# A change to a kernel

A Trainium2 kernel in raw Bass. Each change is traced through the code before it is run; then its result is given, and at the end why.

## The inputs

From the reference program:

~~~python
D_MODEL = 1024
BATCH = 1
SEQ = 512
DEPTH = 1
HEAD_DIM = 64
A_Q_HEADS = 8
A_KV_HEADS = 2
A_GROUP = A_Q_HEADS // A_KV_HEADS
B_HEADS = 4
B_V_DIM = 2 * HEAD_DIM
A_WIDTH = A_Q_HEADS * HEAD_DIM
B_WIDTH = B_HEADS * B_V_DIM
GRID_W = 64
ROPE_THETA = 10000.0
Q_BLOCK = 128
EPS = 1e-6
LN_EPS = 1e-5
PEER_HEADS = 8
PEER_N_KEYS = 128
PEER_N_EXPERTS = PEER_N_KEYS * PEER_N_KEYS
PEER_QUERY_DIM = 256
PEER_HALF = PEER_QUERY_DIM // 2
PEER_TOPK = 16
PEER_TOKEN_BLOCK = 128
DN_ALPHA = (2.0 * DEPTH) ** 0.25
DN_BETA = (8.0 * DEPTH) ** -0.25
COLS_A_Q = A_Q_HEADS * HEAD_DIM
COLS_A_KV = A_KV_HEADS * HEAD_DIM
COLS_B_QK = B_HEADS * 2 * HEAD_DIM
COLS_B_V = B_HEADS * B_V_DIM
COLS_GATES = 2 * D_MODEL
IN_COLS = COLS_A_Q + 2 * COLS_A_KV + 2 * COLS_B_QK + COLS_B_V + COLS_GATES
SPLIT_1 = COLS_A_Q
SPLIT_2 = SPLIT_1 + COLS_A_KV
SPLIT_3 = SPLIT_2 + COLS_A_KV
SPLIT_4 = SPLIT_3 + COLS_B_QK
SPLIT_5 = SPLIT_4 + COLS_B_QK
SPLIT_6 = SPLIT_5 + COLS_B_V
def setup_inputs(seed: int = 0) -> dict:
    key = jax.random.key(seed)
    ks = jax.random.split(key, 21)
    L, D = DEPTH, D_MODEL
    def nrm(k, shape, scale):
        return jax.random.normal(k, shape, jnp.float32) * scale
    return {
        'x': nrm(ks[0], (BATCH, SEQ, D), 1.0),
        'w_in': nrm(ks[1], (L, D, IN_COLS), D ** -0.5),
        'b_gate': nrm(ks[2], (L, COLS_GATES), 0.01),
        'q_norm_a': 1.0 + nrm(ks[3], (L, HEAD_DIM), 0.02),
        'k_norm_a': 1.0 + nrm(ks[4], (L, HEAD_DIM), 0.02),
        'lambda_q1': nrm(ks[5], (L, HEAD_DIM), 0.1),
        'lambda_k1': nrm(ks[6], (L, HEAD_DIM), 0.1),
        'lambda_q2': nrm(ks[7], (L, HEAD_DIM), 0.1),
        'lambda_k2': nrm(ks[8], (L, HEAD_DIM), 0.1),
        'subln_b': 1.0 + nrm(ks[9], (L, B_V_DIM), 0.02),
        'w_proj_a': nrm(ks[10], (L, A_WIDTH, D), A_WIDTH ** -0.5 * DN_BETA),
        'w_proj_b': nrm(ks[11], (L, B_WIDTH, D), B_WIDTH ** -0.5 * DN_BETA),
        'w_out': nrm(ks[12], (L, D, D), D ** -0.5 * DN_BETA),
        'ln1_g': 1.0 + nrm(ks[13], (L, D), 0.02),
        'ln1_b': nrm(ks[14], (L, D), 0.01),
        'w_query': nrm(ks[15], (L, D, PEER_HEADS * PEER_QUERY_DIM), D ** -0.5),
        'sub_keys': nrm(ks[16], (L, PEER_HEADS, 2, PEER_N_KEYS, PEER_HALF), PEER_HALF ** -0.5),
        'u_table': nrm(ks[17], (L, PEER_N_EXPERTS, D), D ** -0.5),
        'v_table': nrm(ks[18], (L, PEER_N_EXPERTS, D), DN_BETA),
        'ln2_g': 1.0 + nrm(ks[19], (L, D), 0.02),
        'ln2_b': nrm(ks[20], (L, D), 0.01),
    }
def setup_inputs(seed=0):
    import zlib
    import numpy as np
    out = dict(_drawn_inputs(seed))
    spreads = {}
    factors = {'b_gate': 8.0,
     'q_norm_a': 8.0,
     'k_norm_a': 8.0,
     'lambda_q1': 8.0,
     'lambda_k2': 2.803,
     'subln_b': 3.821,
     'ln2_g': 2.834,
     'ln2_b': 5.898}
    for name, (base, spread) in spreads.items():
        noise = np.random.default_rng([zlib.crc32(name.encode()), seed]).standard_normal(out[name].shape)
        drawn = base * np.exp(spread * noise) if base else spread * noise
        out[name] = __import__('jax').numpy.asarray(drawn.astype(out[name].dtype))
    for name, factor in factors.items():
        out[name] = (out[name] * factor).astype(out[name].dtype)
    return out
~~~

## The kernel

This version passes the check below. Parts that the changes do not touch are left out, as marked.

~~~python
from contextlib import ExitStack
import numpy as np
import concourse.bass as bass
from concourse import mybir
F32 = mybir.dt.float32
U32 = mybir.dt.uint32
I32 = mybir.dt.int32
ALU = mybir.AluOpType
ACT = mybir.ActivationFunctionType
AX = mybir.AxisListType
ds = bass.ds
P = 128
T, D = 512, 1024
NB = T // P
KD = D // P
HD = 64
AH, BH = 8, 4
NS_A, NS_B = AH, 2 * BH
NSM = NS_A + NS_B
UNITS = AH + BH
KA, KB, VA, VB, QA, QB, GT, COLS = 0, 128, 640, 768, 1280, 1792, 2304, 4352
# ... lines 22 to 28 stand in the diff
HI = 2 * HEADS
SLOTS = HEADS * TOPK
RING = 8
BATCH = 4
GROUPS = SLOTS // RING
BPG = RING // BATCH
# ... lines 35 to 39 left out
W_BUFS = 3
GATE_W, BRANCH_W, OUT_W, LN1_W, QUERY_W, N_W = 0, 1, 5, 9, 10, 18
assert N_W % W_BUFS == 0
DVE_STEPS = 183
# ... lines 44 to 60 stand in the diff
        def sb(name, shape, dt=F32):
            return ctx.enter_context(nc.sbuf_tensor(name, shape, dt))
        def sem(name):
            return ctx.enter_context(nc.semaphore(name))
        bank = [ctx.enter_context(nc.psum_tensor(f"bank{i}", [P, 512], F32)) for i in range(8)]
        ring = sb("ring", [P, RING * 2 * D])
        proj = sb("proj", [P, NB * COLS])
# ... lines 68 to 70 left out
        h_new = sb("h_new", [P, D])
        h_cur = sb("h_cur", [P, D])
        diag = sb("diag", [P, RING // 2, P])
        y_dve = sb("y_dve", [P, D])
        ident = sb("ident", [P, P])
        zeros = sb("zeros", [P, P])
        rope = sb("rope", [P, 4, NB * HD])
        gains = sb("gains", [P, 2, HD])
        subln = sb("subln", [P, 2 * HD])
        iota16 = sb("iota16", [P, TOPK])
        lam_e = sb("lam_e", [P, 4])
        neg_lam = sb("neg_lam", [P, 1])
        ss = sb("ss", [P, 8])
        root = sb("root", [P, 8])
# ... lines 85 to 99 left out
        idx_cur = sb("idx_cur", [P, SLOTS], I32)
        idx_slot = sb("idx_slot", [P, RING], I32)
        gate_new = sb("gate_new", [P, SLOTS])
        gate_cur = sb("gate_cur", [P, SLOTS])
        dots = sb("dots", [P, RING])
        gelu = sb("gelu", [P, RING])
        wts = sb("wts", [P, RING])
        def uv(k):
            return ring[:, k * 2 * D:(k + 1) * 2 * D]
        xT = ring[:, 0:KD * T].rearrange("p (b k t) -> p b k t", b=NB, k=KD)
        wi_flat = [ring[:, KD * T + i * KD * CW:KD * T + (i + 1) * KD * CW] for i in range(WI_BUFS)]
        wi = [piece.rearrange("p (k c) -> p k c", k=KD) for piece in wi_flat]
# ... lines 112 to 117 stand in the diff
            if n % W_BUFS < 2:
                return wbuf[:, n % W_BUFS, c:c + width]
            return proj[:, c // 512 * COLS + c % 512:c // 512 * COLS + c % 512 + width]
# ... lines 121 to 130 left out
        cand = W(2, 2048).rearrange("p (h n) -> p h n", h=HEADS)
        eq1 = W(4, 2048).rearrange("p (k a) -> p k a", a=TOPK)
        eq2 = W(0, 2048).rearrange("p (k a) -> p k a", a=TOPK)
# ... lines 134 to 139 left out
        wi_landed = [sem(f"wi_landed{i}") for i in range(WI_BUFS)]
        tiles_ready = sem("tiles_ready")
        tiles_by_act = sem("tiles_by_act")
        tiles_by_dve = sem("tiles_by_dve")
# ... lines 144 to 146 left out
        late_tiles_copied = sem("late_tiles_copied")
        key_meansq_ready = sem("key_meansq_ready")
        key_roots_ready = sem("key_roots_ready")
# ... lines 150 to 152 left out
        lam_dots_ready = sem("lam_dots_ready")
        lam_exp_ready = sem("lam_exp_ready")
# ... lines 155 to 188 left out
        s_ready = sem("s_ready")
        cv_shifted = sem("cv_shifted")
        gate_exp_ready = sem("gate_exp_ready")
# ... lines 192 to 205 stand in the diff
        fin_step = sem("fin_step")
        begin_step = sem("begin_step")
        out_ready = sem("out_ready")
# ... lines 209 to 214 left out
        class Steps:
            def __init__(self, eng, semaphore, base):
                self.eng, self.sem, self.base, self.n = eng, semaphore, base, 0
            def did(self, ins):
                ins.then_inc(self.sem, 1)
# ... lines 220 to 222 left out
            def pass_wait(self):
                self.wait()
                self.eng.sem_inc(waits_passed, 1)
            def alone(self, ins):
                self.did(ins)
                self.wait()
# ... lines 229 to 241 stand in the diff
                sp.dma_start(wi_flat[p % WI_BUFS], win_d[p * P:(p + 1) * P, :]).then_inc(wi_landed[p % WI_BUFS], 16)
            for tb in range(NB):
                sp.dma_start(ring[:, tb * D:(tb + 1) * D], xT_d[tb]).then_inc(xT_landed[tb], 16)
                if tb == 0:
# ... lines 246 to 248 left out
            sp.dma_start(ident[:], ident_d).then_inc(consts_landed, 16)
            sp.dma_start(rope[:], rope_d).then_inc(consts_landed, 16)
            sp.dma_start(gains[:].rearrange("p a d -> p (a d)"), gains_d.to_broadcast([P, 2 * HD])).then_inc(consts_landed, 16)
            sp.dma_start(subln[:], subln_d.to_broadcast([P, 2 * HD])).then_inc(consts_landed, 16)
            sp.dma_start(iota16[:], iota_d.to_broadcast([P, TOPK])).then_inc(consts_landed, 16)
            sp.dma_start(W(5, 4 * HD), lam_d.to_broadcast([P, 4 * HD])).then_inc(consts_landed, 16)
            for p in range(3, NCH):
                if p >= WI_BUFS:
                    q = p - WI_BUFS
                    sp.wait_ge(tiles_ready, (q + 1) * NB if q < KV_CH else KV_CH * NB + q - KV_CH + 1)
# ... lines 259 to 271 left out
            def stream(b, before):
                for n in range(N_W):
# ... lines 274 to 283 left out
                    if n >= W_BUFS:
                        semaphore, per_block, count = release[n - W_BUFS]
                        sp.wait_ge(semaphore, b * per_block + count)
                    elif before[n] is not None:
                        sp.wait_ge(*before[n])
                    landed = w_landed[n % W_BUFS]
                    if n == GATE_W:
                        sp.dma_start(wbuf[:, 0, :], bgate_d.to_broadcast([P, 2 * D])).then_inc(landed, 16)
                    elif n == LN1_W:
                        sp.dma_start(wbuf[:, 0, :], ln1_d.to_broadcast([P, 2 * D])).then_inc(landed, 16)
# ... lines 294 to 301 left out
            sp.sem_inc(out_stored, 16)
# ... lines 303 to 306 left out
            for j in range(2):
                sp.wait_ge(query_ready, 6 + j)
                sp.dma_start(wbuf[:, j, :], win_d[(KV_CH + j) * P:(KV_CH + j + 1) * P, :]).then_inc(late_landed[j], 16)
            with sp.Fori(1, LATE_GROUPS) as it:
                for j in range(2):
                    sp.wait_ge(late_tiles_ready, (it * 2 + j - 1) * LATE)
                    sp.dma_start(wbuf[:, j, :], win_d[ds((it * 2 + KV_CH + j) * P, P), :]).then_inc(late_landed[j], 16)
            def round_(b, before):
                stream(b, before)
                sp.wait_ge(chosen, b + 1)
                sp.dma_start(ln2, ln2_d.to_broadcast([P, 2 * D])).then_inc(ln2_landed, 16)
# ... lines 318 to 324 left out
        def _(pool):
            nc.gpsimd.memset(zeros[:], 0.0).then_inc(zeros_set, 1)
            pool.wait_ge(tiles_ready, KV_CH * NB + QG_CH)
            def begin(c):
                pool.wait_ge(chosen, c + 1)
                pool.sem_inc(waits_passed, 1)
                nc.gpsimd.tensor_copy(idx_cur[:], idx_new[:]).then_inc(idx_taken, 1)
                pool.wait_ge(idx_taken, c + 1)
# ... lines 333 to 339 stand in the diff
                        pool.wait_ge(idx_staged, G * (RING // BATCH) + k // BATCH + 1)
                    pool.sem_inc(waits_passed, 1)
                    nc.gpsimd.indirect_dma_start(
                        out=uv(k), out_offset=None, in_=uv_d,
                        in_offset=bass.IndirectOffsetOnAxis(ap=idx_slot[:, k:k + 1], axis=0)).then_inc(uv_landed[k], 16)
            with pool.Fori(0, NB) as c:
                begin(c)
                with pool.Fori(0, GROUPS) as g:
                    group(c * GROUPS + g, g)
# ... lines 349 to 358 stand in the diff
                                  bank[p % 2 * 4 + tb][:, 0:CW]).then_inc(tiles_by_dve, 1)
            setup = Steps(dve, setup_step, 0)
            def rope_tables(kind, b):
                return rope[:, 2 * kind, ds(b * HD, HD)], rope[:, 2 * kind + 1, ds(b * HD, HD)]
            def rotate(steps, out, x, tmp, n, kind, b, last):
# ... lines 364 to 371 left out
                for side in range(2):
                    if kind == 0:
                        o_ap = t4[:, :, side, :].rearrange("p (n a) d -> p n a d", a=2)
                        x_ap = x4[:, :, 1 - side, :].rearrange("p (n a) d -> p n a d", a=2)
                        s_ap = s4[:, :, side, :].unsqueeze(1).to_broadcast([P, n, 2, half])
                    else:
                        o_ap, x_ap = t4[:, :, side, :], x4[:, :, 1 - side, :]
                        s_ap = s4[:, 0, side, :].unsqueeze(1).to_broadcast([P, n, half])
                    steps.did(v.tensor_tensor(o_ap, x_ap, s_ap, ALU.mult))
                hx = "p (n d) -> p n d"
                steps.alone(v.tensor_tensor(out.rearrange(hx, n=n), x.rearrange(hx, n=n),
                                            cos.unsqueeze(1).to_broadcast([P, n, HD]), ALU.mult))
                ins = v.tensor_tensor(out, out, tmp, ALU.add)
                if last is None:
# ... lines 386 to 393 stand in the diff
            ka = proj[:].rearrange("p (b c) -> p b c", b=NB)[:, :, KA:KA + 2 * HD]
            setup.alone(v.tensor_tensor(sq.rearrange("p (b c) -> p b c", b=NB), ka, ka, ALU.mult))
            setup.alone(v.tensor_reduce(ss[:], sq.rearrange("p (n d) -> p n d", d=HD), AX.X, ALU.add))
            v.tensor_scalar(ss[:], ss[:], 1.0 / HD, EPS, ALU.mult, ALU.add).then_inc(key_meansq_ready, 1)
            lam = W(5, 4 * HD).rearrange("p (a d) -> p a d", a=4)
            lam_prod = work[:, 5120 + 4 * HD:5120 + 6 * HD].rearrange("p (a d) -> p a d", a=2)
            for a in range(2):
                setup.did(v.tensor_tensor(lam_prod[:, a, :], lam[:, 2 * a, :], lam[:, 2 * a + 1, :], ALU.mult))
            setup.wait()
            v.tensor_reduce(lam_e[:, 0:2], lam_prod, AX.X, ALU.add).then_inc(lam_dots_ready, 1)
            setup.did(v.tensor_scalar(subln[:], subln[:], 1.0 - LAMBDA_INIT, None, ALU.mult))
            dve.wait_ge(lam_exp_ready, 1)
            setup.alone(v.tensor_tensor(neg_lam[:], lam_e[:, 3:4], lam_e[:, 2:3], ALU.subtract))
            setup.alone(v.tensor_scalar(neg_lam[:], neg_lam[:], -LAMBDA_INIT, None, ALU.add))
            dve.wait_ge(key_roots_ready, 1)
# ... lines 409 to 421 left out
            def root_of(steps, b, which, src, n, scale, eps):
                v.tensor_scalar(ss[:, 0:n], src, scale, eps, ALU.mult, ALU.add).then_inc(meansq_ready, 1)
# ... lines 424 to 442 left out
            def attend(b, step):
# ... lines 444 to 450 left out
                if AH <= u < UNITS:
# ... lines 452 to 457 left out
                    v.scalar_tensor_tensor(probs[m0 % 4], probs[m1 % 4], rs_inv[:, m1:m1 + 1], probs[m0 % 4],
                                           ALU.mult, ALU.add).then_inc(combined_ready, 1)
                u = step - 3
                if 0 <= u < AH:
                    dve.wait_ge(probs_ready, b * NSM + u + 1)
                    steps.alone(v.reciprocal(rs_inv[:, u:u + 1], rsum[:, u:u + 1]))
                    dve.wait_ge(o_ready, b * UNITS + u + 1)
                    v.tensor_scalar(yab[:, u * HD:(u + 1) * HD], bank[6 + u % 2][:, 0:HD],
                                    rs_inv[:, u:u + 1], None, ALU.mult).then_inc(o_taken, 1)
                elif AH <= u < UNITS:
                    dve.wait_ge(o_ready, b * UNITS + u + 1)
# ... lines 469 to 486 stand in the diff
                    else:
                        dve.wait_ge(out_stored, b * 16)
                    q = proj[:, ds(b * COLS + QA, 512)]
                    sq, qy, tmp = W(2, 512), W(3, 512), W(4, 512)
                    hx = "p (n d) -> p n d"
                    steps.alone(v.tensor_tensor(sq, q, q, ALU.mult))
                    steps.alone(v.tensor_reduce(ss[:], sq.rearrange(hx, n=AH), AX.X, ALU.add))
                    root_of(steps, b, 0, ss[:], AH, 1.0 / HD, EPS)
                    steps.alone(v.tensor_tensor(qy.rearrange(hx, n=AH), q.rearrange(hx, n=AH),
                                                rinv[:].unsqueeze(2).to_broadcast([P, AH, HD]), ALU.mult))
                    steps.alone(v.tensor_tensor(qy.rearrange(hx, n=AH), qy.rearrange(hx, n=AH),
# ... lines 498 to 502 left out
                elif name == "subln":
# ... lines 504 to 512 left out
                    v.tensor_tensor(yb.rearrange(hx, n=BH), yb.rearrange(hx, n=BH),
                                    subln[:].unsqueeze(1).to_broadcast([P, BH, 2 * HD]), ALU.mult).then_inc(y_ready, 1)
                elif name == "merge":
                    dve.wait_ge(gates_ready, 2 * b + 2)
                    for n in range(2):
# ... lines 518 to 524 left out
                        v.tensor_tensor(m, m, t, ALU.add).then_inc(merged_ready, 1)
                elif name == "ln1":
# ... lines 527 to 539 left out
                    v.tensor_tensor(h_new[:], h_new[:], wbuf[:, 0, D:2 * D], ALU.add).then_inc(h_ready, 1)
                elif name.startswith("top"):
                    n = int(name[-1])
                    dve.wait_ge(s_ready, 4 * b + n + 1)
                    dve.sem_inc(waits_passed, 1)
# ... lines 545 to 558 left out
                elif name == "choose0":
                    steps.wait()
                    steps.alone(v.tensor_copy(gsum[:], cv[:, :, 0]))
                    v.tensor_tensor(cv[:], cv[:], gsum[:].unsqueeze(2).to_broadcast([P, HEADS, TOPK]),
# ... lines 563 to 565 left out
                    paf, pbf = small[2], small[3]
                    sif = work[:, 2048 + 8 * SLOTS:2048 + 10 * SLOTS].rearrange("p (h i k) -> p h i k", h=HEADS, i=2)
                    steps.did(v.tensor_scalar(pa, cif, 4, None, ALU.logical_shift_right))
                    steps.did(v.tensor_scalar(pb, cif, TOPK - 1, None, ALU.bitwise_and))
# ... lines 570 to 585 stand in the diff
                    steps.did(v.tensor_tensor(gate_new[:].rearrange("p (h k) -> p h k", h=HEADS), cv[:],
                                              gsum[:].unsqueeze(2).to_broadcast([P, HEADS, TOPK]), ALU.mult))
                    if not isinstance(b, int) or b > 0:
# ... lines 589 to 595 stand in the diff
                for k in ks:
                    dve.wait_ge(uv_landed[k], (G + 1) * 16)
                    u = uv(k)[:, 0:D]
                    ins = v.tensor_tensor_reduce(out=u, in0=u, in1=h_cur[:], scale=1.0, scalar=0.0, op0=ALU.mult,
                                                 op1=ALU.add, accum_out=dots[:, k:k + 1])
                ins.then_inc(dots_ready, 1)
                steps = Steps(dve, gather_step, B)
                dve.wait_ge(gelu_ready, B + 1)
# ... lines 604 to 616 stand in the diff
                steps.did(v.memset(y_dve[:], 0.0))
                steps.did(v.tensor_copy(gate_cur[:], gate_new[:]))
                steps.alone(v.tensor_copy(h_cur[:], h_new[:]))
# ... lines 620 to 626 stand in the diff
                steps.wait()
                v.tensor_tensor(y_out, y_out, y_dve[:], ALU.add).then_inc(y_free, 1)
                dve.wait_ge(y_free, c + 2)
                return steps
            def finish(c, steps):
# ... lines 632 to 634 left out
                steps.alone(v.bn_aggr(fmv[:], fstats[:]))
                v.tensor_scalar(fmv[:, 1:2], fmv[:, 1:2], LN_EPS, None, ALU.add).then_inc(var_ready, 1)
                dve.wait_ge(froot_ready, c + 1)
                steps.alone(v.reciprocal(froot[:], froot[:]))
                steps.alone(v.tensor_scalar(y_out, y_out, fmv[:, 0:1], froot[:, 0:1], ALU.subtract, ALU.mult))
                dve.wait_ge(ln2_landed, 16 * (NB - 1) if isinstance(c, int) and c == NB - 1 else (c + 1) * 16)
# ... lines 641 to 647 stand in the diff
                steps = add_up(b - 1)
                begin(b)
# ... lines 650 to 685 stand in the diff
                a.activation(kT[:, t * T:(t + 1) * T], bank[2 + t][:], ACT.Copy).then_inc(kT_ready, 1)
            def take_root(b, which, n):
                act.wait_ge(meansq_ready, 3 * b + which + 1)
                a.activation(root[:, 0:n], ss[:, 0:n], ACT.Sqrt).then_inc(roots_ready, 1)
            def two_tiles(b, asked, done, dst, scale=1.0):
                for n in range(2):
                    act.wait_ge(asked, 2 * b + n + 1)
                    a.activation(dst[:, 4 * n:4 * n + 4, :].rearrange("p t q -> p (t q)"), bank[2 + n][:],
                                 ACT.Copy, scale=scale).then_inc(done, 1)
            def attend(b, step):
                u = step - 2
                if 0 <= u < UNITS:
                    act.wait_ge(pT_tiles_ready, b * UNITS + u + 1)
                    a.activation(pT[u % 2], bank[4 + u % 2][:], ACT.Copy).then_inc(pT_ready, 1)
                if step < UNITS:
                    for m in softmaxes(step):
                        act.wait_ge(negmax_ready, b * NSM + m + 1)
                        a.activation(probs[m % 4], bank[2 + m % 2][:], ACT.Exp, bias=negmax[:, m:m + 1],
                                     accum_out=rsum[:, m:m + 1]).then_inc(probs_ready, 1)
            def stages(name, b):
                if name == "sigmoid":
                    for n in range(2):
                        act.wait_ge(gate_logits_ready, 2 * b + n + 1)
                        g = proj[:, ds(b * COLS + GT + n * D, D)]
                        a.activation(g, g, ACT.Sigmoid).then_inc(gates_ready, 1)
                elif name == "rope":
# ... lines 712 to 717 stand in the diff
                    take_root(b, 1, BH)
                elif name == "y_copy":
                    two_tiles(b, y_tiles_ready, yT_ready, yT)
                elif name == "m_copy":
                    two_tiles(b, m_tiles_ready, mT_ready, mT)
                elif name == "ln1":
                    take_root(b, 2, 1)
                elif name == "h_copy":
                    two_tiles(b, h_tiles_ready, hT_ready, hT)
                elif name.startswith("qq_copy"):
                    n = int(name[-1])
                    act.wait_ge(query_ready, 8 * b + 2 * n + 2)
                    a.activation(qqT[:, 4 * n:4 * n + 4, :].rearrange("p t q -> p (t q)"), bank[4 + n][:],
                                 ACT.Copy).then_inc(qqT_ready, 1)
                elif name.startswith("s_copy"):
                    n = int(name[-1])
# ... lines 734 to 757 stand in the diff
                in_order(stages, batch, b)
# ... lines 759 to 790 stand in the diff
                    ins = t_.transpose(bank[2 + t][:, kb * P:(kb + 1) * P],
                                       krot[:, kb * 640 + t * P:kb * 640 + (t + 1) * P], ident[:])
                ins.then_inc(key_tiles_ready, 1)
# ... lines 794 to 796 left out
            def two_tiles(src, done):
                for n in range(2):
                    for j in range(4):
                        ins = t_.transpose(bank[2 + n][:, j * P:(j + 1) * P], src[:, (4 * n + j) * P:(4 * n + j + 1) * P],
                                           ident[:])
                    ins.then_inc(done, 1)
# ... lines 803 to 815 left out
            def attend(b, step):
# ... lines 817 to 821 left out
                if 0 <= u < UNITS:
# ... lines 823 to 827 left out
                    for j in range(NB):
                        ins = t_.transpose(bank[4 + u % 2][:, j * P:(j + 1) * P], pu[:, j * P:(j + 1) * P], ident[:])
                    ins.then_inc(pT_tiles_ready, 1)
                w = step - 2
                if 0 <= w < UNITS:
# ... lines 833 to 836 left out
                    for kc in range(NB):
                        c0 = kc * COLS + (VA + (w // 4) * HD if w < AH else VB + (w - AH) * 2 * HD)
                        ins = t_.matmul(bank[6 + w % 2][:, 0:width], pT[w % 2][:, kc * P:(kc + 1) * P],
                                        proj[:, c0:c0 + width], start=(kc == 0), stop=(kc == NB - 1))
                    ins.then_inc(o_ready, 1)
            def stages(name, b):
                if name == "q_tiles":
                    pe.wait_ge(q_roped, 2 * b + 2)
# ... lines 845 to 850 stand in the diff
                    pe.wait_ge(y_ready, b + 1)
                    two_tiles(yab, y_tiles_ready)
                elif name == "branches":
                    pe.wait_ge(yT_ready, 2 * b + 2)
                    for n in range(4):
                        landed(b, BRANCH_W + n)
                        for k in range(4):
                            ins = t_.matmul(bank[4 + n][:], yT[:, 4 * (n % 2) + k, :],
                                            weights(BRANCH_W + n, k, 512),
                                            start=(k == 0), stop=(k == 3))
                        ins.then_inc(branch_ready, 1)
                elif name == "m_tiles":
                    pe.wait_ge(merged_ready, 2 * b + 2)
                    two_tiles(merged, m_tiles_ready)
                elif name == "outproj":
                    pe.wait_ge(mT_ready, 2 * b + 2)
                    for n in range(4):
                        landed(b, OUT_W + n)
                        for k in range(KD):
                            ins = t_.matmul(bank[4 + n // 2][:, n % 2 * 256:n % 2 * 256 + 256], mT[:, k, :],
                                            weights(OUT_W + n, k, 256),
                                            start=(k == 0), stop=(k == KD - 1))
                        ins.then_inc(outproj_ready, 1)
                elif name == "h_tiles":
                    pe.wait_ge(h_ready, b + 1)
                    two_tiles(h_new, h_tiles_ready)
                elif name.startswith("query"):
                    pe.wait_ge(hT_ready, 2 * b + 2)
                    for q in range(2 * int(name[-1]), 2 * int(name[-1]) + 2):
                        landed(b, QUERY_W + q)
                        for j in range(2):
                            ct = 2 * q + j
                            for k in range(KD):
                                ins = t_.matmul(bank[4 + ct // 4][:, ct % 4 * P:ct % 4 * P + P],
                                                weights(QUERY_W + q, k * 2 + j, P),
                                                hT[:, k, :], start=(k == 0), stop=(k == KD - 1))
                        ins.then_inc(query_ready, 1)
                elif name.startswith("keys"):
# ... lines 889 to 893 left out
                    for j in range(4):
                        ins = t_.matmul(bank[2 + n % 2][:, j * P:(j + 1) * P], qqT[:, 4 * n + j, :],
                                        sub_keys[n % 2][:, j * P:(j + 1) * P], start=True, stop=True)
                    ins.then_inc(keyscores_ready, 1)
            def clear(c):
# ... lines 899 to 916 stand in the diff
            with pe.Fori(0, LATE_GROUPS) as g:
                for j in range(2):
                    pe.wait_ge(late_landed[j], g * 16 + 16)
                    w = wbuf[:, j, :].rearrange("p (k c) -> p k c", k=KD)
                    for tb in range(1, NB):
                        pe.wait_ge(late_tiles_copied, (g * 2 + j) * LATE + tb)
                        for k in range(KD):
# ... lines 924 to 937 stand in the diff
        ang = pos.astype(np.float32)[:, None] * freqs[None, :]
        cos, sin = np.cos(ang), np.sin(ang)
        return np.concatenate([cos, cos], 1), np.concatenate([-sin, sin], 1)
# ... lines 941 to 984 left out
~~~

## The check

Each version is built for the chip and then run in the instruction-level simulator with its race detector on. The run must end, and the outputs must be finite and agree with the reference within bounds. A version can fail by a data race, a semaphore race, a deadlock, NaN or inf, wrong values, a read of memory that it has not written, or a refusal by the build. The simulator fills memory that was never written with NaN and refuses most reads of bytes that still belong to an earlier tile.

## Change 1, to the kernel above

~~~diff
--- before.py
+++ after.py
@@ -22,7 +22,10 @@
 CW = 256
 NCH = COLS // CW
 KV_CH = QA // CW
-QG_CH = NCH - KV_CH
+Q_CH = (GT - QA) // CW
+G_CH = NCH - KV_CH - Q_CH
+QG_CH = Q_CH + G_CH
+K_CH = -(-VA // CW)
 WI_BUFS = 6
 LATE = NB - 1
 HEADS, NK, TOPK = 8, 128, 16
@@ -44,17 +47,27 @@
 BEGIN_STEPS = 3
 FIN_STEPS = 8
 A_STEPS = UNITS + 3
-ORDER = (["G", "gates", "rope", "G", "q_tiles", "G", "q_copy", "sigmoid"]
-         + [x for u in range(A_STEPS) for x in ([f"attend{u}"] + (["G"] if u % 2 else []))]
-         + ["subln", "G", "y_tiles", "y_copy", "G", "branches", "G", "merge", "G", "m_tiles", "m_copy", "outproj",
-            "G", "G", "ln1", "G", "h_tiles", "h_copy", "query0", "G", "qq_copy0", "keys0", "query1", "G", "s_copy0",
-            "qq_copy1", "keys1", "top0", "query2", "G", "s_copy1", "qq_copy2", "keys2", "G", "top1", "query3", "G",
-            "s_copy2", "qq_copy3", "keys3", "G", "top2", "G", "s_copy3", "G", "top3", "cand",
-            "G", "best0", "G", "best1", "G", "choose0", "G", "choose1"])
+SELECT = ["h_tiles", "h_copy", "query0", "G2", "qq_copy0", "keys0", "query1", "G2", "s_copy0",
+          "qq_copy1", "keys1", "top0", "query2", "G2", "s_copy1", "qq_copy2", "keys2", "G2", "top1", "query3", "G2",
+          "s_copy2", "qq_copy3", "keys3", "G2", "top2", "G1", "s_copy3", "G1", "top3", "cand",
+          "G0", "best0", "G0", "best1", "G0", "choose0", "G0", "choose1", "G0", "choose2"]
+ORDER = (["G2", "rope", "G2", "q_tiles", "gates", "G2", "q_copy", "sigmoid"]
+         + [x for u in range(A_STEPS) for x in ([f"attend{u}"] + (["G1"] if u % 2 else []))]
+         + ["subln", "G2", "y_tiles", "y_copy", "G2", "branches", "G2", "merge", "G2", "m_tiles", "m_copy", "outproj",
+            "G2", "G2", "ln1", "G2"] + SELECT)
 BATCHES = SLOTS // BATCH
-assert ORDER.count("G") <= BATCHES
-ORDER += ["G"] * (BATCHES - ORDER.count("G"))
+def is_batch(name):
+    return name[0] == "G"
+places = [name for name in ORDER if is_batch(name)]
+assert len(places) <= BATCHES, len(places)
+ORDER += ["G2"] * (BATCHES - len(places))
+FIRST_ORDER = (["rope", "q_tiles", "q_copy"]
+               + [x for u in range(A_STEPS) for x in ([f"attend{u}"] + ([f"gate_tile{u}"] if u < G_CH else [])
+                                                      + ([f"gate_copy{u - 1}"] if 0 < u <= G_CH else []))]
+               + ["subln", "y_tiles", "y_copy", "gates", "sigmoid", "branches", "merge", "m_tiles", "m_copy", "outproj",
+                  "ln1"] + [name for name in SELECT if not is_batch(name)])
 LATE_GROUPS = QG_CH // 2
+LATE_BY_DVE, LAST_BY_DVE = 3, 2
 def build(nc, x_d, xT_d, win_d, wch_d, bgate_d, ln1_d, ln2_d, gains_d, subln_d, lam_d, rope_d, ident_d, iota_d,
           uv_d, out_d):
     with ExitStack() as ctx:
@@ -112,6 +125,8 @@
         def W(i, n=1024):
             return work[:, i * 1024:i * 1024 + n]
         xT_late = W(0, LATE * D).rearrange("p (b k t) -> p b k t", b=LATE, k=KD)
+        diags = ([diag[:, i, :] for i in range(RING // 2)]
+                 + [proj[:, i * COLS + 512:i * COLS + 512 + P] for i in range(RING // 2)])
         old_keys = proj[:].rearrange("p (b c) -> p b c", b=NB)[:, :, 0:512]
         def weights(n, k, width):
             c = k * width
@@ -192,14 +207,13 @@
         chosen = sem("chosen")
         idx_taken = sem("idx_taken")
         idx_staged = sem("idx_staged")
-        pe_slots_free = sem("pe_slots_free")
-        dve_slots_free = sem("dve_slots_free")
+        slot_free = [sem(f"slot_free{k}") for k in range(RING)]
         gather_step = sem("gather_step")
         waits_passed = sem("waits_passed")
         uv_landed = [sem(f"uv_landed{k}") for k in range(RING)]
         dots_ready = sem("dots_ready")
         gelu_ready = sem("gelu_ready")
-        diag_ready = sem("diag_ready")
+        diags_ready = sem("diags_ready")
         y_free = sem("y_free")
         var_ready = sem("var_ready")
         froot_ready = sem("froot_ready")
@@ -229,13 +243,21 @@
         def in_order(stage, batch, b, done=0):
             n = place = 0
             for name in ORDER:
-                if name != "G":
+                if not is_batch(name):
                     stage(name, b)
-                elif batch is not None:
-                    place += 1
-                    if place * (BATCHES - done) // BATCHES > n:
-                        batch(b - 1, (done + n) // BPG, (done + n) % BPG)
-                        n += 1
+                    continue
+                place += 1
+                if place * (BATCHES - done) // BATCHES > n:
+                    batch(b - 1, (done + n) // BPG, (done + n) % BPG, int(name[1]))
+                    n += 1
+        def summed_by_dve(bt, n):
+            return [bt * BATCH + k for k in ([], [3], [1, 3], [1, 2, 3])[n]]
+        def tile_copied(p, tb):
+            if p < K_CH:
+                return (tiles_by_act if tb < 2 else tiles_by_dve, 2 * p + tb % 2 + 1)
+            if p < KV_CH:
+                return (tiles_by_act, 2 * K_CH + (p - K_CH) * NB + tb + 1)
+            return (tiles_by_act, 2 * K_CH + (KV_CH - K_CH) * NB + p - KV_CH + 1)
         @block.sync
         def _(sp):
             def load_piece(p):
@@ -333,7 +355,7 @@
                 pool.sem_inc(waits_passed, 1)
             def group(G, g):
                 for k in range(RING):
-                    pool.wait_ge(dve_slots_free if k % 2 else pe_slots_free, G * (RING // 2) + k // 2 + 1)
+                    pool.wait_ge(slot_free[k], G + 1)
                     if k % BATCH == 0:
                         nc.gpsimd.tensor_copy(idx_slot[:, k:k + BATCH],
                                               idx_cur[:, ds(g * RING + k, BATCH)]).then_inc(idx_staged, 1)
@@ -349,10 +371,8 @@
         @block.vector
         def _(dve):
             v = nc.vector
-            dve.sem_inc(tiles_by_dve, 4)
             dve.sem_inc(y_free, 1)
-            dve.sem_inc(dve_slots_free, RING // 2)
-            for p in range(KV_CH):
+            for p in range(K_CH):
                 for tb in (2, 3):
                     dve.wait_ge(tiles_ready, p * NB + tb + 1)
                     v.tensor_copy(proj[:, tb * COLS + p * CW:tb * COLS + (p + 1) * CW],
@@ -386,8 +406,8 @@
                     steps.did(ins)
                 else:
                     ins.then_inc(last, 1)
-            dve.wait_ge(tiles_by_act, 4 + 2 * KV_CH)
-            dve.wait_ge(tiles_by_dve, 4 + 2 * KV_CH)
+            dve.wait_ge(tiles_by_act, 2 * K_CH)
+            dve.wait_ge(tiles_by_dve, 2 * K_CH)
             dve.wait_ge(consts_landed, 16 * N_CONSTS)
             krot = work[:, 0:2560]
             sq, ktmp, ky = work[:, 2560:3072], work[:, 3072:3584], work[:, 3584:4096]
@@ -469,18 +489,19 @@
                     c0 = AH * HD + (u - AH) * 2 * HD
                     v.tensor_copy(yab[:, c0:c0 + 2 * HD], bank[6 + u % 2][:, 0:2 * HD]).then_inc(o_taken, 1)
             def stages(name, b):
-                if name == "gates":
+                if name == "rope":
                     hold["steps"] = Steps(dve, dve_step, b * DVE_STEPS)
                 steps = hold["steps"]
                 if name == "gates":
-                    if isinstance(b, int):
-                        dve.wait_ge(late_tiles_copied if b else tiles_by_act,
-                                    (QG_CH + 2) * LATE if b else 4 + 2 * KV_CH + QG_CH)
+                    if isinstance(b, int) and b == 0:
+                        dve.wait_ge(*tile_copied(NCH - 1, 0))
                     landed(b, GATE_W)
                     for n in range(2):
                         g = proj[:, ds(b * COLS + GT + n * D, D)]
                         v.tensor_tensor(g, g, wbuf[:, 0, n * D:(n + 1) * D], ALU.add).then_inc(gate_logits_ready, 1)
                 elif name == "rope":
+                    if isinstance(b, int):
+                        dve.wait_ge(*((late_tiles_copied, (QG_CH + 2) * LATE) if b else tile_copied(KV_CH + Q_CH - 1, 0)))
                     if isinstance(b, int) and b == 0:
                         dve.wait_ge(keys_roped, NB)
                         dve.wait_ge(key_tiles_ready, 5)
@@ -570,16 +591,18 @@
                     steps.alone(v.tensor_copy(sif, si[:].rearrange("p (h i) k -> p h i k", i=2)))
                     steps.did(v.tensor_copy(paf, pa))
                     steps.alone(v.tensor_copy(pbf, pb))
-                elif name == "choose1":
+                elif name in ("choose1", "choose2"):
                     paf, pbf, e1, e2 = small[2], small[3], small[4], small[5]
                     sif = work[:, 2048 + 8 * SLOTS:2048 + 10 * SLOTS].rearrange("p (h i k) -> p h i k", h=HEADS, i=2)
-                    for pf, eq, e, i in ((paf, eq1, e1, 0), (pbf, eq2, e2, 1)):
-                        steps.alone(v.tensor_tensor(eq, pf.unsqueeze(2).to_broadcast([P, SLOTS, TOPK]),
-                                                    iota16[:].unsqueeze(1).to_broadcast([P, SLOTS, TOPK]), ALU.is_equal))
-                        eq4 = eq.rearrange("p (h k) a -> p h k a", h=HEADS)
-                        steps.alone(v.tensor_tensor(eq4, eq4, sif[:, :, i, :].unsqueeze(2)
-                                                    .to_broadcast([P, HEADS, TOPK, TOPK]), ALU.mult))
-                        steps.alone(v.tensor_reduce(e, eq, AX.X, ALU.add))
+                    pf, eq, e, i = (paf, eq1, e1, 0) if name == "choose1" else (pbf, eq2, e2, 1)
+                    steps.alone(v.tensor_tensor(eq, pf.unsqueeze(2).to_broadcast([P, SLOTS, TOPK]),
+                                                iota16[:].unsqueeze(1).to_broadcast([P, SLOTS, TOPK]), ALU.is_equal))
+                    eq4 = eq.rearrange("p (h k) a -> p h k a", h=HEADS)
+                    steps.alone(v.tensor_tensor(eq4, eq4, sif[:, :, i, :].unsqueeze(2)
+                                                .to_broadcast([P, HEADS, TOPK, TOPK]), ALU.mult))
+                    steps.alone(v.tensor_reduce(e, eq, AX.X, ALU.add))
+                    if name == "choose1":
+                        return
                     dve.wait_ge(gate_exp_ready, b + 1)
                     steps.alone(v.tensor_reduce(gsum[:], cv[:], AX.X, ALU.add))
                     steps.alone(v.reciprocal(gsum[:], gsum[:]))
@@ -589,7 +612,7 @@
                         dve.wait_ge(idx_taken, b)
                     v.scalar_tensor_tensor(idx_new[:], e1, float(NK), e2, ALU.mult, ALU.add).then_inc(chosen, 1)
                     assert steps.n == DVE_STEPS, steps.n
-            def batch(c, g, bt):
+            def batch(c, g, bt, by_dve):
                 G = c * GROUPS + g
                 B = G * BPG + bt
                 ks = range(bt * BATCH, (bt + 1) * BATCH)
@@ -604,13 +627,16 @@
                 sl = slice(bt * BATCH, (bt + 1) * BATCH)
                 steps.alone(v.tensor_tensor(wts[:, sl], gelu[:, sl], gate_cur[:, ds(g * RING + bt * BATCH, BATCH)],
                                             ALU.mult))
-                dve.wait_ge(pe_slots_free, G * (RING // 2) + (bt + 1) * (BATCH // 2))
-                for k in ks[::2]:
-                    v.tensor_scalar(diag[:, k // 2, :], ident[:], wts[:, k:k + 1], None, ALU.mult).then_inc(diag_ready, 1)
-                for k in ks[1::2]:
+                own = summed_by_dve(bt, by_dve)
+                for k in ks:
+                    if k not in own:
+                        dve.wait_ge(slot_free[k], G + 1)
+                        ins = v.tensor_scalar(diags[k], ident[:], wts[:, k:k + 1], None, ALU.mult)
+                ins.then_inc(diags_ready, 1)
+                for k in own:
                     v.scalar_tensor_tensor(y_dve[:], uv(k)[:, D:2 * D], wts[:, k:k + 1], y_dve[:],
-                                           ALU.mult, ALU.add).then_inc(dve_slots_free, 1)
-                    dve.wait_ge(dve_slots_free, (G + 1) * (RING // 2) + k // 2 + 1)
+                                           ALU.mult, ALU.add).then_inc(slot_free[k], 1)
+                    dve.wait_ge(slot_free[k], G + 2)
             def begin(b):
                 steps = Steps(dve, begin_step, b * BEGIN_STEPS)
                 dve.wait_ge(dve_step, (b + 1) * DVE_STEPS)
@@ -620,7 +646,8 @@
                 assert steps.n == BEGIN_STEPS, steps.n
             def add_up(c):
                 steps = Steps(dve, fin_step, c * FIN_STEPS)
-                dve.wait_ge(pe_slots_free, (c + 1) * (SLOTS // 2) + RING // 2)
+                for k in range(RING):
+                    dve.wait_ge(slot_free[k], (c + 1) * GROUPS + 1)
                 for n in range(2):
                     col = slice(n * 512, (n + 1) * 512)
                     steps.did(v.scalar_tensor_tensor(y_out[:, col], h_cur[:, col], ALPHA, bank[n][:], ALU.mult, ALU.add))
@@ -641,7 +668,8 @@
                 steps.alone(v.tensor_tensor(y_out, y_out, ln2[:, 0:D], ALU.mult))
                 v.tensor_tensor(y_out, y_out, ln2[:, D:2 * D], ALU.add).then_inc(out_ready, 1)
                 assert steps.n == FIN_STEPS, steps.n
-            in_order(stages, None, 0)
+            for name in FIRST_ORDER:
+                stages(name, 0)
             begin(0)
             def round_(b, done):
                 in_order(stages, batch, b, done)
@@ -650,36 +678,34 @@
                 finish(b - 1, steps)
             with dve.Fori(0, LATE_GROUPS) as g:
                 for bt in range(BPG):
-                    batch(0, g, bt)
+                    batch(0, g, bt, LATE_BY_DVE)
             round_(1, LATE_GROUPS * BPG)
             with dve.Fori(2, NB) as b:
                 round_(b, 0)
             with dve.Fori(0, GROUPS) as g:
                 for bt in range(BPG):
-                    batch(NB - 1, g, bt)
+                    batch(NB - 1, g, bt, LAST_BY_DVE)
             dve.wait_ge(out_stored, 16 * NB)
             finish(NB - 1, add_up(NB - 1))
         @block.scalar
         def _(act):
             a = nc.scalar
-            act.sem_inc(tiles_by_act, 4)
             act.sem_inc(late_tiles_copied, 2 * LATE)
             for p in range(KV_CH):
-                for tb in (0, 1):
+                for tb in range(2 if p < K_CH else NB):
                     act.wait_ge(tiles_ready, p * NB + tb + 1)
                     a.activation(proj[:, tb * COLS + p * CW:tb * COLS + (p + 1) * CW],
                                  bank[p % 2 * 4 + tb][:, 0:CW], ACT.Copy).then_inc(tiles_by_act, 1)
+                if p == K_CH:
+                    act.wait_ge(key_meansq_ready, 1)
+                    a.activation(root[:], ss[:], ACT.Sqrt).then_inc(key_roots_ready, 1)
+                    act.wait_ge(lam_dots_ready, 1)
+                    a.activation(lam_e[:, 2:4], lam_e[:, 0:2], ACT.Exp).then_inc(lam_exp_ready, 1)
             def copy_first_block(n):
                 act.wait_ge(tiles_ready, KV_CH * NB + n + 1)
-                a.activation(proj[:, QA + n * CW:QA + (n + 1) * CW], bank[n % 2][:, 0:CW],
-                             ACT.Copy).then_inc(tiles_by_act, 1)
-            for n in range(2):
-                copy_first_block(n)
-            act.wait_ge(lam_dots_ready, 1)
-            a.activation(lam_e[:, 2:4], lam_e[:, 0:2], ACT.Exp).then_inc(lam_exp_ready, 1)
-            act.wait_ge(key_meansq_ready, 1)
-            a.activation(root[:], ss[:], ACT.Sqrt).then_inc(key_roots_ready, 1)
-            for n in range(2, QG_CH):
+                a.activation(proj[:, QA + n * CW:QA + (n + 1) * CW],
+                             bank[4 + n if n < Q_CH else (n - Q_CH) % 2][:, 0:CW], ACT.Copy).then_inc(tiles_by_act, 1)
+            for n in range(Q_CH):
                 copy_first_block(n)
             for t in range(5):
                 act.wait_ge(key_tiles_ready, t + 1)
@@ -712,6 +738,8 @@
                     take_root(b, 0, AH)
                 elif name == "q_copy":
                     two_tiles(b, q_tiles_ready, qT_ready, qT, SCALE)
+                elif name.startswith("gate_copy"):
+                    copy_first_block(Q_CH + int(name[9:]))
                 elif name.startswith("attend"):
                     attend(b, int(name[6:]))
                 elif name == "subln":
@@ -734,24 +762,25 @@
                     act.wait_ge(keyscores_ready, 4 * b + n + 1)
                     a.activation(s[:, 4 * n:4 * n + 4, :].rearrange("p t q -> p (t q)"), bank[2 + n % 2][:],
                                  ACT.Copy).then_inc(s_ready, 1)
-                elif name == "choose1":
+                elif name == "choose2":
                     act.wait_ge(cv_shifted, b + 1)
                     a.activation(cv[:], cv[:], ACT.Exp).then_inc(gate_exp_ready, 1)
-            def batch(c, g, bt):
+            def batch(c, g, bt, by_dve):
                 act.wait_ge(dots_ready, (c * GROUPS + g) * BPG + bt + 1)
                 a.activation(gelu[:, bt * BATCH:(bt + 1) * BATCH], dots[:, bt * BATCH:(bt + 1) * BATCH],
                              ACT.Gelu).then_inc(gelu_ready, 1)
             def finish(c):
                 act.wait_ge(var_ready, c + 1)
                 a.activation(froot[:], fmv[:, 1:2], ACT.Sqrt).then_inc(froot_ready, 1)
-            in_order(stages, None, 0)
+            for name in FIRST_ORDER:
+                stages(name, 0)
             with act.Fori(0, LATE_GROUPS) as g:
                 for j in range(2):
                     for tb in range(1, NB):
                         act.wait_ge(late_tiles_ready, (g * 2 + j) * LATE + tb)
                         a.activation(proj[:, ds(tb * COLS + QA + (g * 2 + j) * CW, CW)],
                                      bank[1 + 3 * j + tb][:, 0:CW], ACT.Copy).then_inc(late_tiles_copied, 1)
-                    batch(0, g, j)
+                    batch(0, g, j, LATE_BY_DVE)
             in_order(stages, batch, 1, LATE_GROUPS * BPG)
             finish(0)
             with act.Fori(2, NB) as b:
@@ -759,32 +788,35 @@
                 finish(b - 1)
             with act.Fori(0, GROUPS) as g:
                 for bt in range(BPG):
-                    batch(NB - 1, g, bt)
+                    batch(NB - 1, g, bt, LAST_BY_DVE)
             finish(NB - 1)
         @block.tensor
         def _(pe):
             t_ = nc.tensor
-            pe.sem_inc(pe_slots_free, RING // 2)
+            for k in range(RING):
+                pe.sem_inc(slot_free[k], 1)
             for p in range(KV_CH):
                 pe.wait_ge(wi_landed[p], 16)
                 for tb in range(NB):
                     if p == 0:
                         pe.wait_ge(xT_landed[tb], 16)
-                    pe.wait_ge(tiles_by_act if tb < 2 else tiles_by_dve, p * 2 + tb % 2 + 1)
+                    if p >= 2:
+                        pe.wait_ge(*tile_copied(p - 2, tb))
                     for k in range(KD):
                         ins = t_.matmul(bank[p % 2 * 4 + tb][:, 0:CW], xT[:, tb, k, :], wi[p][:, k, :],
                                         start=(k == 0), stop=(k == KD - 1))
                     ins.then_inc(tiles_ready, 1)
-            with pe.Fori(0, QG_CH // WI_BUFS) as it:
-                for i in range(WI_BUFS):
-                    buf = (KV_CH + i) % WI_BUFS
-                    pe.wait_ge(wi_landed[buf], (it + (KV_CH + i) // WI_BUFS + 1) * 16)
-                    pe.wait_ge(tiles_by_act, it * WI_BUFS + (i + 2 * KV_CH + 3))
-                    for k in range(KD):
-                        ins = t_.matmul(bank[i % 2][:, 0:CW], xT[:, 0, k, :], wi[buf][:, k, :],
-                                        start=(k == 0), stop=(k == KD - 1))
-                    ins.then_inc(tiles_ready, 1)
+            def first_block_tile(p, in_bank, before):
+                pe.wait_ge(wi_landed[p % WI_BUFS], (p // WI_BUFS + 1) * 16)
+                pe.wait_ge(*before)
+                for k in range(KD):
+                    ins = t_.matmul(bank[in_bank][:, 0:CW], xT[:, 0, k, :], wi[p % WI_BUFS][:, k, :],
+                                    start=(k == 0), stop=(k == KD - 1))
+                ins.then_inc(tiles_ready, 1)
+            for n in range(Q_CH):
+                first_block_tile(KV_CH + n, 4 + n, tile_copied(KV_CH - 2, n))
             pe.wait_ge(keys_roped, NB)
+            pe.wait_ge(*tile_copied(KV_CH + Q_CH - 1, 0))
             krot = work[:, 0:2560]
             for t in range(5):
                 for kb in range(NB):
@@ -845,6 +877,10 @@
                     if not isinstance(b, int) or b > 0:
                         pe.wait_ge(s_ready, 4 * b)
                     two_tiles(qrot, q_tiles_ready)
+                elif name.startswith("gate_tile"):
+                    n = int(name[9:])
+                    p = KV_CH + Q_CH + n
+                    first_block_tile(p, n % 2, tile_copied(KV_CH - 1, n) if n < 2 else tile_copied(p - 2, 0))
                 elif name.startswith("attend"):
                     attend(b, int(name[6:]))
                 elif name == "y_tiles":
@@ -899,18 +935,22 @@
                 pe.wait_ge(y_free, c + 1)
                 for n in range(2):
                     t_.matmul(bank[n][:, 0:2], zeros[:], zeros[:, 0:2], start=True, stop=False, skip_group_check=True)
-            def batch(c, g, bt):
+            def add_slot(G, bt, k):
+                pe.wait_ge(diags_ready, G * BPG + bt + 1)
+                for n in range(2):
+                    ins = t_.matmul(bank[n][:], diags[k], uv(k)[:, D + n * 512:D + (n + 1) * 512],
+                                    start=False, stop=False, skip_group_check=True)
+                ins.then_inc(slot_free[k], 1)
+            def summed_by_pe(bt, by_dve):
+                return [k for k in range(bt * BATCH, (bt + 1) * BATCH) if k not in summed_by_dve(bt, by_dve)]
+            def batch(c, g, bt, by_dve):
                 if isinstance(g, int) and g == 0 and bt == 0:
                     clear(c)
-                G = c * GROUPS + g
-                for k in range(bt * BATCH, (bt + 1) * BATCH, 2):
-                    pe.wait_ge(diag_ready, G * (RING // 2) + k // 2 + 1)
-                    for n in range(2):
-                        ins = t_.matmul(bank[n][:], diag[:, k // 2, :], uv(k)[:, D + n * 512:D + (n + 1) * 512],
-                                        start=False, stop=False, skip_group_check=True)
-                    ins.then_inc(pe_slots_free, 1)
+                for k in summed_by_pe(bt, by_dve):
+                    add_slot(c * GROUPS + g, bt, k)
             pe.wait_ge(zeros_set, 1)
-            in_order(stages, None, 0)
+            for name in FIRST_ORDER:
+                stages(name, 0)
             clear(0)
             pe.wait_ge(s_ready, 4)
             pe.wait_ge(xT_late_landed, 16)
@@ -924,14 +964,15 @@
                             ins = t_.matmul(bank[1 + 3 * j + tb][:, 0:CW], xT_late[:, tb - 1, k, :], w[:, k, :],
                                             start=(k == 0), stop=(k == KD - 1))
                         ins.then_inc(late_tiles_ready, 1)
-                    batch(0, g, j)
+                        for k in summed_by_pe(j, LATE_BY_DVE)[tb - 1:tb if tb < LATE else None]:
+                            add_slot(g, j, k)
             in_order(stages, batch, 1, LATE_GROUPS * BPG)
             with pe.Fori(2, NB) as b:
                 in_order(stages, batch, b)
             clear(NB - 1)
             with pe.Fori(0, GROUPS) as g:
                 for bt in range(BPG):
-                    batch(NB - 1, g, bt)
+                    batch(NB - 1, g, bt, LAST_BY_DVE)
 def rope_table():
     def table(pos, dim):
         freqs = np.float32(10000.0) ** (-np.arange(0, dim, 2, dtype=np.float32) / np.float32(dim))
~~~

### Trace

1. Hunks in order.
- Constants: Q_CH, G_CH, K_CH.
- ORDER gains G0/G1/G2, and FIRST_ORDER is new, as are LATE_BY_DVE=3 and LAST_BY_DVE=2.
- `diags`: four more 128-column tiles in `proj` columns 512..639.
- `slot_free[k]` replaces two slot semaphores, and `diags_ready` replaces `diag_ready`.
- `in_order`, `summed_by_dve` and `tile_copied` change or appear.
- Pool `group` waits on `slot_free[k]`.
- DVE: K pieces only, rope/gates waits moved, choose1 split, batch split by `by_dve`, `add_up` waits.
- ACT: V tiles, key root and lambda exp moved, gate copies moved into attention, choose2, late loop.
- PE: initial increments, `tile_copied` waits, `first_block_tile`, gate tiles in banks 0/1, `add_slot`, late loop with `add_slot` inside the `tb` loop.

2. Constants. KV_CH=5, NCH=17, Q_CH=4, G_CH=8, QG_CH=12, K_CH=ceil(640/256)=3, LATE_GROUPS=6, BATCHES=32, GROUPS=16, BPG=2. Places in ORDER: 3 before attention, 7 for odd u below 15, 7 from subln through ln1, 13 in SELECT, so 30. The assertion passes and 2 are appended. `name[0] == "G"` does not catch "gates" or "gate_tile0".

3. Do the tile counts line up? ACT increments `tiles_by_act` 6 times for pieces 0 to 2, 8 times for pieces 3 and 4, then 12 more. PE at p=2, tb=0 waits `tile_copied(0,0)`=(act,1). At p=4, tb=3 it waits (dve,6). DVE increments twice for each of three pieces, reaching 6. Q tile n in bank 4+n waits `tile_copied(3,n)`=(act,7+n), the copy out of that bank. Rope waits for 18 and gates for 26, exactly the totals. The counts agree.

4. Can the moved ACT key root lock the start? After piece 3 ACT waits `key_meansq_ready`. DVE needs `tiles_by_act` 6, `tiles_by_dve` 6 and the constants, and SP issues the constants before its `tiles_ready` waits. ACT then does Sqrt and Exp, and DVE waits for the exp and then the root. Nothing in this needs piece 4. It closes.

5. Gate tiles in attention. Tile 0 uses bank 0 after `tile_copied(4,0)`, tile 1 bank 1 after `tile_copied(4,1)`, tile 2 bank 0 after the copy of gate tile 0. Attention uses banks 2 to 7 only. PE issues gate_tile n at step n and ACT copies it at step n+1. SP loads piece 16 once `tiles_ready` is 26 (gate tile 1), which does not need any later weight. Key transposes in banks 2 to 6 wait for the last Q copy, 18. Pool touches `ring` only at `tiles_ready` 32, after every xT/wi read. These accesses are ordered.

6. Who else owns `diags[4..7]`? They cover columns 512..639 of each block, the tail of the old keys. `old_keys` and the third weight buffer stop at 512, and V begins at 640. Keys are rotated long before the first batch. DVE writes a full [P,P] tile before PE reads it under `diags_ready`. Reuse waits `slot_free[k] >= G+1`, met by PE's last matmul on that slot or by DVE's own sum. No overlap appears.

7. Can two increments of `slot_free[k]` meet one wait? PE gives 1 at the start. For group G exactly one engine increments, after `uv_landed[k]` reaches (G+1)*16, and Pool issues that gather only at `slot_free[k] >= G+1`. So the increments form a chain. `add_up(c)` waits (c+1)*16+1, the initial 1 plus all groups. `ins.then_inc(diags_ready, 1)` hangs on the last diagonal, since slot 0 of a batch is never in `own`. DVE is a strict FIFO by the Trainium skill's TensorE page on queue depths.

8. The late loop on PE, first trip g=0, j=0. `summed_by_pe(0, 3)` is `[0]`, because `summed_by_dve(0,3)` is [1,2,3]. The slice `[tb - 1:tb if tb < LATE else None]` gives [0] at tb=1 and nothing at tb=2 or 3. So PE runs the tb=1 matmuls, increments `late_tiles_ready` to 1, and then calls `add_slot(0, 0, 0)`, whose first line is `pe.wait_ge(diags_ready, G * BPG + bt + 1)`, that is 1. The tb=2 matmuls stand after this in PE's stream.

9. Who raises `diags_ready` to 1? DVE's batch(0,0,0,3), after `dve.wait_ge(gelu_ready, B + 1)` = 1. Does anything give `gelu_ready` early? The printed increment is in ACT's `batch`. In ACT's late loop that call stands after `for tb in range(1, NB): act.wait_ge(late_tiles_ready, (g * 2 + j) * LATE + tb)`, at the indentation of the `tb` loop. For g=0, j=0 ACT must therefore see `late_tiles_ready` at 1, 2 and 3 before it computes the first gelu.

10. Is the start value of `late_tiles_ready` perhaps above 0? SP reuses wbuf 0 for late piece 2 after `(it * 2 + j - 1) * LATE` = 3, the count after piece 0's three tiles. That fits a start of 0. PE's printed start increments touch only `slot_free`, and ACT's `late_tiles_copied` start of 6 serves a different semaphore. The before version ran batch(0,g,j) on PE after all three tiles, so ACT's order was satisfied.

11. The cycle: PE waits for diags_ready 1 with late_tiles_ready at 1. DVE waits for gelu_ready 1. ACT has copied tile 1 and waits for late_tiles_ready 2. Only PE can give that, behind its own wait. Engine instructions wait in order on each sequencer, and the TensorE page lets only LDWEIGHTS be pulled ahead while matmuls stay in program order, so nothing frees it. Later trips (g=5, j=1) have the same form but are not reached.

12. Remaining places. choose2 on ACT reads `cv` after `cv_shifted`; DVE's 183 steps are split but not changed in number. `hold["steps"]` is set at rope, before any stage that uses steps. The last loop with LAST_BY_DVE=2 calls whole batches on each engine, with no tile wait between.

13. Weighing. The start, attention of block 0 and the slot chain are ordered in the printed lines. The late loop's first trip locks PE, DVE and ACT whatever the timing, before any output is complete. The forecast is a deadlock there.

Verdict before the run: it deadlocks (chance of passing: 3 in 100).

### Result

The version deadlocked.

~~~text
DeadlockException: Deadlock detected!
simulate(): machine quiescent with 13 timeline(s) still parked — deadlock:
  Core 0: PE waits for DVE, DVE waits for ACT, ACT waits for PE.
  The program has branches, so an instruction said to be still to come may never run.
  Core 0: PE is stuck at I-5036 (Matmult, kernel.py:941): diags_ready (Sem190) is 0 and must be >= 1. DVE I-946 (TensorScalarPtr, kernel.py:634) would add 1, but comes 3 instructions after I-6657, where DVE is stuck; 55 more instructions would add to it.
  Core 0: DVE is stuck at I-6657 (FusedRegOps, just before kernel.py:628): gelu_ready (Sem189) is 0 and must be >= 1. ACT I-3630 (Activation, kernel.py:770) would add 1, but comes 7 instructions after I-6704, where ACT is stuck; 55 more instructions would add to it.
  Core 0: ACT is stuck at I-6704 (FusedRegOps, just before kernel.py:781): late_tiles_ready (Sem118) is 1 and must be >= 2. PE I-5032 (Matmult, kernel.py:964) adds 1 on each pass of its loop, and PE is stuck in that loop at I-5036; 5 more instructions would add to it.
  Core 0: PL is stuck at I-6652 (FusedRegOps, just before kernel.py:360): slot_free0 (Sem170) is 1 and must be >= 2. PE I-5037 (Matmult, kernel.py:941) would add 1, but comes 1 instruction after I-5036, where PE is stuck; 27 more instructions would add to it.
  Core 0: SP is stuck at I-6643 (FusedRegOps, just before kernel.py:335): late_tiles_ready (Sem118) is 1 and must be >= 3. P
~~~

## Trying a fix

Step 11 holds: PE's `diags_ready` wait (0, needs 1), DVE's `gelu_ready` wait (0, needs 1) and ACT's `late_tiles_ready` wait (1, needs 2) close the cycle. ACT must compute the gelu before its tile waits; this keeps the new interleaving of `add_slot` on PE.

~~~diff
--- before.py
+++ after.py
@@ -777,9 +777,9 @@
             with act.Fori(0, LATE_GROUPS) as g:
                 for j in range(2):
+                    batch(0, g, j, LATE_BY_DVE)
                     for tb in range(1, NB):
                         act.wait_ge(late_tiles_ready, (g * 2 + j) * LATE + tb)
                         a.activation(proj[:, ds(tb * COLS + QA + (g * 2 + j) * CW, CW)],
                                      bank[1 + 3 * j + tb][:, 0:CW], ACT.Copy).then_inc(late_tiles_copied, 1)
-                    batch(0, g, j, LATE_BY_DVE)
             in_order(stages, batch, 1, LATE_GROUPS * BPG)
             finish(0)
~~~

DVE's dots need gathers whose slots the preceding group frees, never a tile of the same trip, so the gelu can come first. PE's bank reuse waits only for copies two pieces back, which ACT makes before the next piece's gelu. All counts stay the same, and the last copies still bring `late_tiles_copied` to 42. The remaining risk is a race or lock in later rounds that the deadlock hid. Chance of passing: 84 in 100.

The patched version passed the check.

The pass confirms that the moved `batch` call cures the deadlock, with no count changed; the patched version was not run on a chip. "ACT must compute the gelu before its tile waits" is too strong: `add_slot` stands after tile 1, so a gelu between ACT's tile 1 and tile 2 waits would also do. With the patch, all three of ACT's late copies of a piece stand behind `dots_ready`.

## Why change 1 failed

The rule is in the code's waits: a value needed part-way through a producer's loop cannot come from an engine that first waits for an increment that the producer gives only after that point. Before the change, PE called `batch(0, g, j)` only after all three tiles, so the same ACT order was safe. A chip would hang too (not run): the Trainium skill's page on debugging hangs names unsatisfiable semaphore waits as a cause.

The trace in hindsight. The forecast was right; steps 8, 9 and 11 decide the case and hold.

Recounted: 30 batch places and 2 appended, tile waits of 18 and 26, and `tiles_ready` 26 at gate tile 1 and 32 at the end.

Step 10 inferred a start of 0 for `late_tiles_ready`; the reported value after tile 1 settles it. Steps 4, 5 and 6 lean partly on left-out lines (SP's loading, attention, key rotation), and step 12's unchanged 183 was asserted without a count. The patched version leaves those places as they are and passed.

To carry over. When a change interleaves a consumer's work into a producer loop on one engine, run the first trip on every engine in the chain and check that none waits for anything the producer gives only after that point before giving the value now needed there.
